# A change to a kernel

A Trainium2 kernel in Tile for eight cores. Each change is traced through the code before it is run; then its result is given, and at the end why.

## The inputs

From the reference program:

~~~python
D_MODEL = 1024
BATCH = 1
SEQ = 512
DEPTH = 2
CHUNK = 64
N_HEADS_M = 4
DH_M = 256
W_M = N_HEADS_M * DH_M
CONV_W = 4
N_HEADS_A = 8
DH_A = 128
W_A = N_HEADS_A * DH_A
N_HEADS_IDX = 8
DH_IDX = 64
IDX_W_SCALE = (N_HEADS_IDX ** -0.5) * (DH_IDX ** -0.5)
TOPK_MAX = 256
Q_BLOCK = 128
D_FF = 2816
ROPE_THETA = 10000.0
EPS = 1e-6
NEG = -1e30
FORGET_BIAS_LO = 3.0
FORGET_BIAS_HI = 6.0
SPLITS = (W_M, W_M, W_M, W_M, N_HEADS_M, N_HEADS_M, W_A, DH_A, DH_A,
          N_HEADS_IDX * DH_IDX, N_HEADS_IDX, DH_IDX, D_MODEL, D_MODEL)
N_IN = sum(SPLITS)
OFF_F = 4 * W_M + N_HEADS_M
kernel_name = 'hybrid_mlstm_dsa_sandwich_block'
_drawn_inputs = setup_float32
def setup_float32(seed: int = 0) -> dict:
    key = jax.random.key(0)
    ks = jax.random.split(key, 16)
    def nrm(k, shape, scale):
        return jax.random.normal(k, shape, jnp.float32) * scale
    def gain(k, shape):
        return 1.0 + 0.05 * jax.random.normal(k, shape, jnp.float32)
    b_in = nrm(ks[6], (DEPTH, N_IN), 0.02)
    b_in = b_in.at[:, OFF_F:OFF_F + N_HEADS_M].add(
        jnp.linspace(FORGET_BIAS_LO, FORGET_BIAS_HI, N_HEADS_M, dtype=jnp.float32))
    return {
        'x': nrm(ks[0], (BATCH, SEQ, D_MODEL), 1.0),
        'norm_mix_pre': gain(ks[1], (DEPTH, D_MODEL)),
        'norm_mix_post': gain(ks[2], (DEPTH, D_MODEL)),
        'norm_ffn_pre': gain(ks[3], (DEPTH, D_MODEL)),
        'norm_ffn_post': gain(ks[4], (DEPTH, D_MODEL)),
        'w_in': nrm(ks[5], (DEPTH, D_MODEL, N_IN), D_MODEL ** -0.5),
        'b_in': b_in,
        'conv_qk': nrm(ks[7], (DEPTH, CONV_W, 2 * W_M), CONV_W ** -0.5),
        'norm_mlstm_head': gain(ks[8], (DEPTH, W_M)),
        'norm_idx_k': gain(ks[9], (DEPTH, DH_IDX)),
        'w_branch_mlstm': nrm(ks[10], (DEPTH, W_M, D_MODEL), W_M ** -0.5),
        'w_branch_attn': nrm(ks[11], (DEPTH, W_A, D_MODEL), W_A ** -0.5),
        'w_out': nrm(ks[12], (DEPTH, D_MODEL, D_MODEL), D_MODEL ** -0.5),
        'w_ffn_gate': nrm(ks[13], (DEPTH, D_MODEL, D_FF), D_MODEL ** -0.5),
        'w_ffn_up': nrm(ks[14], (DEPTH, D_MODEL, D_FF), D_MODEL ** -0.5),
        'w_ffn_down': nrm(ks[15], (DEPTH, D_FF, D_MODEL), D_FF ** -0.5),
    }
def setup_float32(seed=0):
    import zlib
    import numpy as np
    out = dict(_drawn_inputs(seed))
    spreads = {}
    factors = {}
    for name, (base, spread) in spreads.items():
        noise = np.random.default_rng([zlib.crc32(name.encode()), seed]).standard_normal(out[name].shape)
        drawn = base * np.exp(spread * noise) if base else spread * noise
        out[name] = __import__('jax').numpy.asarray(drawn.astype(out[name].dtype))
    for name, factor in factors.items():
        out[name] = (out[name] * factor).astype(out[name].dtype)
    return out
def setup_inputs():
    return {k: jnp.asarray(v).astype(jnp.bfloat16) for k, v in setup_float32(0).items()}
~~~

## The kernel

This version passes the check below. Parts that the changes do not touch are left out, as marked.

~~~python
import contextlib
import math
import numpy as np
import ml_dtypes
import concourse.bass as bass
from concourse import mybir
from concourse.replica_groups import get_cc_xor_peer_info
BF = mybir.dt.bfloat16
F32 = mybir.dt.float32
ALU = mybir.AluOpType
ACTF = mybir.ActivationFunctionType
AX = mybir.AxisListType
G8 = [list(range(8))]
S = 512
DEPTH = 2
EPS = 1e-6
NEG = -1e30
OFF_MQ, OFF_MK, OFF_MV, OFF_MO = 0, 1024, 2048, 3072
OFF_IF = 4096
OFF_AQ = 4104
OFF_AK = 5128
OFF_GM = 5968
KVW = 840
IDX_W_SCALE = (8 ** -0.5) * (64 ** -0.5)
C8 = ("core_a", "core_b", "hbm")
CH = [q * 2 + j for j in range(2) for q in range(4)]
def input_shard_spec():
    return {
        "x": (None, C8, None),
        "w_ffn_gate": (None, None, C8),
        "w_ffn_up": (None, None, C8),
        "w_ffn_down": (None, C8, None),
    }
def _rope_table(dim):
    half = dim // 2
    inv = 10000.0 ** (-np.arange(half, dtype=np.float32) / np.float32(half))
    ang = np.arange(S, dtype=np.float32)[:, None] * inv[None, :].astype(np.float32)
    c, s = np.cos(ang).astype(np.float32), np.sin(ang).astype(np.float32)
    return np.concatenate([c, c], 1), np.concatenate([-s, s], 1)
def kernel(tc, ins, outs):
# ... lines 41 to 51 left out
        np.roll(eye, 64, axis=0),
# ... lines 53 to 62 left out
    NB = bf_np.shape[1]
# ... lines 64 to 67 left out
        for kh in range(2):
# ... lines 69 to 82 left out
    ):
        def psum(name, shape=(128, 512)):
            return pp.tile(list(shape), F32, name=name, tag="acc")
        def psum_t(shape, dt, name):
            return pt.tile(shape, dt, name=name, tag="tr")
        def f32w(name, shape=(128, 512)):
            return tp.tile(list(shape), F32, name=name, tag="f32w", bufs=5)
        tiles_of, dgs_of = {}, {}
        def small(name, shape, dt=F32, bufs=2):
            tiles_of[name] = t_ = tp.tile(list(shape), dt, name=name, tag=name, bufs=bufs)
            return t_
        def act_set(name):
            tc.keep_in_program_order(nc.scalar.preload_act_table_set(name))
        def warm(n, w=384):
            for _ in range(n):
                tc.keep_in_program_order(nc.tensor.matmul(idle[:, 0:w], lhsT=EYE, rhs=bc[:, 0:w], start=True, stop=True))
        EXP_SET = "exp_and_others"
        class InOrder:
            def __init__(self, eng):
                self.eng, self.last = eng, None
            def __getattr__(self, name):
                def issue(*a, **k):
                    with contextlib.ExitStack() as st:
                        if self.last is not None:
                            st.enter_context(tc.issue_after(self.last))
                        r = getattr(self.eng, name)(*a, **k)
                    self.last = r.ins
                    return r
                return issue
        pool, stream = InOrder(nc.gpsimd), InOrder(nc.sync)
        MANUAL = {mybir.EngineType.PE, mybir.EngineType.Activation, mybir.EngineType.DVE}
        LN_SET, RSQ_SET, SILU_SET = "natural_log_exp_and_others", "abs_reciprocal_sqrt_and_small", "silu_and_others"
        def exchange(dst, src, pattern, gather, stream):
            with tc.collective(replica_groups=G8, shared_outs=[dst], sems=1, stream=stream) as cc:
                (recv,) = cc.sems
                kw = dict(repeat=pattern) if gather else dict(rearrange=pattern)
                cc.remote_dma_broadcast_einops(dst, src, remote_sem=recv, **kw)
                cc.wait_inc(recv, 16, acquire=[dst])
        def pair_exchange(dst, src, stream):
            with tc.collective(replica_groups=G8, shared_outs=[dst], sems=1, stream=stream) as cc:
                (recv,) = cc.sems
                for arm in tc.SwitchCoreId([mybir.EngineType.Pool], n=128):
                    peer = get_cc_xor_peer_info(arm.logical, 1, node_id_4=arm.node_id_4)
                    cc.remote_dma(dst, src, remote_sem=recv, pid=peer.peer_pid, routing_id=peer.peer_routing_id, dma_engine_mask=peer.peer_dma_mask)
                cc.wait_inc(recv, 16, acquire=[dst])
        def load(dst, src):
            stream.dma_start(out=dst, in_=src)
        def load_cols(dst, src, step):
            for k in range(0, dst.shape[1], step):
                load(dst[:, k:k + step, :], src[:, k:k + step, :])
        x_in = tp.tile([64, 1024], BF, name="x_in", tag="f32w", bufs=5)
        load(x_in[:], ins["x"][0])
        bc = cp.tile([128, NB], BF, name="bc")
        blk = lambda i: bc[:, i * 128:(i + 1) * 128]
        EYE, ONES1024, ONES, ONES256, HEYE = (blk(i) for i in range(5))
        SEL = [blk(5), blk(6)]
        ROLL = blk(7)
        CAT, SAT = bc[:, 1024:1536], bc[:, 1536:2048]
        nc.scalar.dma_start(out=bc[:, 0:384], in_=bf_d[:, 0:384])
        idle = pw.tile([128, 512], F32, name="idle", tag="idle")
        grow = cp.tile([48, 128], BF, name="grow")
        rope = cp.tile([128, 384], F32, name="rope")
        CI, SI, CA, SA = rope[:, 0:64], rope[:, 64:128], rope[:, 128:256], rope[:, 256:384]
        nik_all = cp.tile([64, DEPTH, 64], BF, name="nik_all")
# ... lines 147 to 150 left out
        brow = cp.tile([1, DEPTH, KVW + 8], BF, name="brow")
        nc.scalar.dma_start(out=grow[0:16, :], in_=ins["norm_mix_pre"][:, :].rearrange("l (c p) -> (l c) p", p=128))
        fc = cp.tile([128, 576], F32, name="fc")
        gpost = cp.tile([128, DEPTH, 256], BF, name="gpost")
        TOKQ = fc[:, 448:576]
        EYEF, SELQ, TRIM, SWAP = fc[:, 0:128], fc[:, 128:192], fc[:, 192:320], fc[:, 320:448]
        NORMS = ("norm_mix_pre", "norm_ffn_pre", "norm_ffn_post")
        def indexer_weights(l):
            wl = ins["w_in"][l].rearrange("(k p) c -> p k c", p=128)
            w_kv = wp.tile([128, 8, KVW + 8], BF, name="w_kv")
            load_cols(w_kv[:, :, 256:KVW], wl[:, :, OFF_AK + 256:OFF_AK + KVW], 1)
            load(w_kv[:, :, KVW:KVW + 8], wl[:, :, OFF_IF:OFF_IF + 8])
            return w_kv
# ... lines 164 to 167 left out
        sel = cp.tile([4, 129], F32, name="sel")
        adm = cp.tile([128, 256], F32, name="adm")
        selb = cp.tile([4, 128], BF, name="selb")
        selc = cp.tile([36, 1], BF, name="selc")
        rowB = cp.tile([36, 512], BF, name="rowB")
        kcs = cp.tile([64, DEPTH, 128], F32, name="kcs")
        NP = 30
        prow = cp.tile([32, 128], BF, name="prow")
        pcol = cp.tile([128, NP], F32, name="pcol")
        gcol = cp.tile([128, 48], F32, name="gcol")
        PR = {}
        epsc = cp.tile([128, 1], F32, name="epsc")
        nc.vector.memset(epsc[:], EPS)
        l16 = cp.tile([128, 1], F32, name="l16")
        nc.vector.memset(l16[:], math.log(16.0))
        leps = cp.tile([128, 1], F32, name="leps")
        nc.vector.memset(leps[:], math.log(EPS / 2))
        ones4 = cp.tile([4, 1], F32, name="ones4")
        nc.vector.memset(ones4[:], 1.0)
        def key_tables(l_, eng):
            n_ = nik_all[:, l_, :]
            eng.tensor_tensor(out=kcs[:, l_, 0:64], in0=CI[0:64], in1=n_, op=ALU.mult)
            eng.tensor_tensor(out=kcs[:, l_, 64:96], in0=SI[0:64, 0:32], in1=n_[:, 32:64], op=ALU.mult)
            eng.tensor_tensor(out=kcs[:, l_, 96:128], in0=SI[0:64, 32:64], in1=n_[:, 0:32], op=ALU.mult)
        pid = nc.sync.partition_id()
        def more_constants():
            load(fc[:, 0:192], f32_d[:, 0:192])
            load(rope[0:64, 128:384], rope_d[bass.ds(pid * 64, 64), 128:384])
        def late_constants(part):
            if part == 0:
                load(sel[:], sel_d[bass.ds(pid, 1), :, :].rearrange("o a b -> (o a) b"))
                for h in range(2):
                    load(adm[h * 64:(h + 1) * 64, :], adm_d[bass.ds(pid, 1), h, :].broadcast_to([64, 256]))
                return
            if part == 1:
                load(bc[:, 896:NB], bf_d[:, 896:NB])
                return
            load(nmh[:], ins["norm_mlstm_head"][:, bass.ds(pid * 128, 128)].rearrange("l p -> p l"))
            load(bc[:, 384:896], bf_d[:, 384:896])
            load(fc[:, 192:576], f32_d[:, 192:576])
        def late_rows():
            return [(gpost[q * 32:(q + 1) * 32], ins["norm_mix_post"][:, q * 256:(q + 1) * 256].unsqueeze(0).broadcast_to([32, DEPTH, 256])) for q in range(4)] + [
                (grow[i * 16:(i + 1) * 16, :], ins[NORMS[i]][:, :].rearrange("l (c p) -> (l c) p", p=128)) for i in range(1, 3)]
        def interleave(small_, big):
            for i in range(max(len(small_), len(big))):
                for part in (small_, big):
                    if i < len(part):
                        load(*part[i])
# ... lines 216 to 233 left out
        def param_cols():
            ppr = psum_t([128, NP], BF, "ppr")
            nc.tensor.transpose(ppr[:], prow[0:NP, :], EYE[0:NP, 0:NP])
            nc.scalar.copy(out=pcol[:], in_=ppr[:])
        nmh = cp.tile([128, DEPTH], BF, name="nmh")
        gcol0 = cp.tile([128, 16], F32, name="gcol0")
        def gain_cols(dst, n, copy=nc.vector.tensor_copy):
            pg_ = psum_t([128, n], BF, "pgc")
            nc.tensor.transpose(pg_[:], grow[0:n, :], EYE[0:n, 0:n])
            copy(out=dst[:].rearrange("p (n j q) -> p n j q", j=2, q=4), in_=pg_[:].rearrange("p (n q j) -> p n j q", j=2, q=4))
        def gain(i, l):
            r = i * 16 + l * 8
            src = gcol0 if i == 0 else gcol
            return src[:, r:r + 8].unsqueeze(2).broadcast_to([128, 8, 32])
        def col(*key):
            return pcol[:, PR[key]:PR[key] + 1]
        xT = [ap.tile([128, 8, 32], F32, name=f"xT{hf}") for hf in range(2)]
# ... lines 251 to 253 left out
        for hf in range(2):
# ... lines 255 to 257 left out
        def square(src, hf):
            sq = small(f"sq{hf}", [128, 8, 32], BF, 1)
            nc.scalar.activation(out=sq[:], in_=src, func=ACTF.Square)
            return sq
        def inv_rms(sq, hf):
            pr = psum_t([128, 32], F32, "pr")
            for kk in range(8):
                nc.tensor.matmul(pr[:], lhsT=ONES1024, rhs=sq[:, kk, :], start=kk == 0, stop=kk == 7)
            rs = small(f"rs{hf}", [128, 32], F32, 1)
            nc.scalar.activation(out=rs[:], in_=pr[:], func=ACTF.Abs_reciprocal_sqrt, bias=epsc[:])
            return rs[:].unsqueeze(1).broadcast_to([128, 8, 32])
        def norm_in(zT, hf, g_post):
            sq = square(zT, hf)
            zg = small(f"zg{hf}", [128, 8, 32], F32, 1)
            nc.vector.tensor_tensor(out=zg[:], in0=zT, in1=g_post, op=ALU.mult)
            return zg, sq
        def norm_add(zg, sq, hf, dst):
            rs = inv_rms(sq, hf)
            nc.vector.tensor_tensor(out=zg[:], in0=zg[:], in1=rs, op=ALU.mult)
            nc.vector.tensor_tensor(out=dst, in0=xT[hf][:], in1=zg[:], op=ALU.add)
        def rope_apply(dst, src, Ct, St, n, d, P0, P1, name, eng=nc.vector):
            h = d // 2
            a = tp.tile([128, n, d], F32, name=f"ra{name}", tag=f"ra{n}_{d}")
            b = tp.tile([128, n, d], F32, name=f"rb{name}", tag=f"rb{n}_{d}")
            P = P1 - P0
            cb = Ct[P0:P1].unsqueeze(1).broadcast_to([P, n, d])
            eng.tensor_tensor(out=a[P0:P1], in0=src, in1=cb, op=ALU.mult)
            s1 = St[P0:P1, 0:h].unsqueeze(1).broadcast_to([P, n, h])
            s2 = St[P0:P1, h:d].unsqueeze(1).broadcast_to([P, n, h])
            eng.tensor_tensor(out=b[P0:P1, :, 0:h], in0=src[:, :, h:d], in1=s1, op=ALU.mult)
            eng.tensor_tensor(out=b[P0:P1, :, h:d], in0=src[:, :, 0:h], in1=s2, op=ALU.mult)
            eng.tensor_tensor(out=dst, in0=a[P0:P1], in1=b[P0:P1], op=ALU.add)
        hT = ap.tile([128, 8, 64], BF, name="hT")
        hTlo = ap.tile([128, 8, 64], BF, name="hTlo")
        def layer_pre(l, hf, h_all, zT_fn=None, g_post=None):
            hp_ = ap.tile([128, 8, 32], BF, name=f"hp{hf}")
# ... lines 294 to 314 left out
        def gathered(name):
            return ap.tile([128, 2, 8, 8, 32], BF, name=name, tag="h_all")
        def squares():
            return [wp.tile([128, 8, 1024], BF, name=n_) for n_ in ("w_bm", "w_ba", "w_o")]
# ... lines 319 to 321 left out
        for hf in (0, 1, 0, 1):
            next(pre[hf], None)
        for l in range(DEPTH):
# ... lines 325 to 331 left out
            w_m = w_m1 if l else wp.tile([128, 8, 512], BF, name="w_m", tag="w_m")
            def load_m(i, o):
                load_cols(w_m[:, :, i * 128:(i + 1) * 128], wl[:, :, bass.ds(o + pid * 128, 128)], 2)
# ... lines 335 to 337 left out
            w_ag = w_ag1 if l else wp.tile([128, 8, 384], BF, name="w_ag", tag="w_ag")
            w_aq, w_g = w_ag[:, :, 0:128], w_ag[:, :, 128:384]
            def load_square(w_, src, k0=0, k1=8, l=l):
                for k in range(k0, k1):
                    for c in range(2):
                        load(w_[:, k, c * 512:(c + 1) * 512], src[l, k * 128:(k + 1) * 128, c * 512:(c + 1) * 512])
            def load_late():
                if l == 0:
                    late_constants(1)
                load_m(2, OFF_MV)
                if l == 0:
                    late_constants(2)
                load_m(3, OFF_MO)
                for i in range(2):
                    load_cols(w_g[:, :, i * 128:(i + 1) * 128], wl[:, :, bass.ds(OFF_GM + i * 1024 + pid * 128, 128)], 2)
            def load_ffn():
                w_f2 = wp.tile([128, 8, 704], BF, name="w_f2", tag="w_m")
                w_fg, w_fu = w_f2[:, :, 0:352], w_f2[:, :, 352:704]
                load_cols(w_fg, ins["w_ffn_gate"][l].rearrange("(k p) c -> p k c", p=128), 1)
                load_cols(w_fu, ins["w_ffn_up"][l].rearrange("(k p) c -> p k c", p=128), 1)
                w_fd = wp.tile([128, 3, 1024], BF, name="w_fd", tag="w_ag")
                for kt in range(3):
                    r = 128 if kt < 2 else 96
                    for c in range(2):
                        load(w_fd[:r, kt, c * 512:(c + 1) * 512], ins["w_ffn_down"][l, kt * 128:kt * 128 + r, c * 512:(c + 1) * 512])
                return w_f2, w_fd
            def own_mm(dst, w, c0, c1, n, idx=False):
                srcs = [hT] + ([hTlo] if (hp and idx) else [])
                for si, src in enumerate(srcs):
                    for kk in range(8):
                        for g, c in enumerate((c0, c1)):
                            nc.tensor.matmul(dst[g * 64:(g + 1) * 64], lhsT=src[:, kk, :], rhs=w[:, CH[kk], c:c + n], start=si == 0 and kk == 0, stop=False)
                for g, c in enumerate((c0, c1)):
                    nc.tensor.matmul(dst[g * 64:(g + 1) * 64], lhsT=ones_row[:, 0:64], rhs=brow[0:1, l, c:c + n], start=False, stop=True)
            def proj(name, w, c0, ps_=None, k0=0, k1=8):
                ps_ = ps_ or psum(name)
                for kk in range(k0, k1):
                    nc.tensor.matmul(ps_[:], lhsT=w[:, CH[kk], c0:c0 + 128], rhs=h_all[:, :, :, kk, :], start=kk == 0, stop=kk == 7)
                return ps_[:].rearrange("p (h r t) -> p h r t", h=2, t=32)
            def proj_part(ps_, w, c0, hf, k0=0, k1=8):
                for kk in range(k0, k1):
                    nc.tensor.matmul(ps_[:, hf * 256:(hf + 1) * 256], lhsT=w[:, CH[kk], c0:c0 + 128], rhs=h_all[:, hf, :, kk, :], start=kk == 0, stop=kk == 7)
            def tokens(ps_):
                return ps_[:].rearrange("p (h r t) -> p h r t", h=2, t=32)
            def nat(t_):
                return t_.rearrange("p (r h t) -> p h r t", h=2, t=32)
            qkT = ap.tile([128, 2, 2, 512], BF, name="qkT", tag="qkT")
            pres = {}
            def conv_weights(l_, i):
                dg = small(f"dg{i}", [128, 4, 128], BF, 1)
                for j in range(4):
                    c_ = col(("cq", "ck")[i], l_, j)
                    if l_ == 0:
                        nc.scalar.activation(out=dg[:, j, :], in_=EYE, func=ACTF.Copy, scale=c_)
                    else:
                        pool.tensor_scalar_mul(out=dg[:, j, :], in0=EYE, scalar1=c_)
                dgs_of[l_, i] = dg
            def qk_evac(i, pq):
                pre = small("pre", [128, 516], BF)
                nc.gpsimd.memset(pre[:, 0:4], 0.0)
                nc.scalar.activation(out=nat(pre[:, 4:516]), in_=pq, func=ACTF.Identity, bias=col(("mq", "mk")[i], l, 0))
                pres[i] = pre
            def qk_conv(i):
                dg, pre = dgs_of[l, i], pres[i]
                pc = psum("pc")
                for j in range(4):
                    nc.tensor.matmul(pc[:], lhsT=dg[:, j, :], rhs=pre[:, 1 + j:513 + j], start=j == 0, stop=j == 3)
                nc.scalar.activation(out=qkT[:, 0, i, :], in_=pc[:], func=ACTF.Silu)
# ... lines 406 to 432 left out
            ki4 = tp.tile([64, 4, 64], BF, name="ki4")
# ... lines 434 to 445 left out
            NK = 2 if hp else 1
# ... lines 447 to 449 left out
            kip = tp.tile([128, 2, 64], BF, name="kip")
            nc.scalar.copy(out=kip[:, 0:NK], in_=ptk[:, 0:NK])
            kv_all = ap.tile([128, 4, 8, 64], BF, name="kv_all", tag="kv_all")
# ... lines 453 to 468 left out
            if hp:
                qir = tp.tile([128, 4, 64], F32, name="qir", tag="qir")
                rope_apply(qir[:], piq[:, 0:256].rearrange("p (n d) -> p n d", n=4), CI, SI, 4, 64, 0, 128, "qi")
                qi2 = tp.tile([128, 4, 2, 64], BF, name="qi2")
                nc.vector.tensor_copy(out=qi2[:, :, 0, :], in_=qir[:])
                nc.vector.tensor_tensor(out=qi2[:, :, 1, :], in0=qir[:], in1=qi2[:, :, 0, :], op=ALU.subtract)
            else:
                qi2 = tp.tile([128, 2, 2, 64], BF, name="qi2")
# ... lines 477 to 480 left out
            wsel = tp.tile([128, 4, 64], F32 if hp else BF, name="wsel")
# ... lines 482 to 488 left out
            if_all = ap.tile([4, 2, 8, 64], F32, name="if_all", tag="if_all")
            exchange(if_all[:], ifp[:], "R p j t -> S p j R t", True, "if")
            NQ = qi2.shape[1]
            def key_value():
                pkv = psum("pkv")
                own_mm(pkv[:, 0:128], w_kv, 0, 128, 128)
                return pkv
            def key_rope(pkv):
                kf = tp.tile([64, 128], F32, name="kf", tag="qir")
                nc.scalar.copy(out=kf[:], in_=pkv[0:64, 0:128])
                kv_tok = tp.tile([128, 128], BF, name="kv_tok")
                nc.scalar.copy(out=kv_tok[64:128, :], in_=pkv[64:128, 0:128])
                rope_apply(kv_tok[0:64, :].unsqueeze(1), kf[:].unsqueeze(1), CA, SA, 1, 128, 0, 64, "k", pool)
                return kv_tok
            qiT = tp.tile([128, 4, 128], BF, name="qiT")
# ... lines 504 to 514 left out
            def half_biases():
                pool.tensor_scalar_mul(out=bo2[:, 4:5], in0=col("aq", l, 0), scalar1=128 ** -0.5)
                pool.tensor_scalar_mul(out=bo2[:, 0:1], in0=col("mo", l, 0), scalar1=0.5)
                pool.tensor_scalar_mul(out=bo2[:, 2:3], in0=col("gm", l, 0), scalar1=0.5)
                pool.tensor_scalar_mul(out=bo2[:, 3:4], in0=col("ga", l, 0), scalar1=0.5)
# ... lines 520 to 523 left out
            rowA = ap.tile([4, 2, 512], F32, name="rowA", tag="zp0")
            rowM = ap.tile([4, 512], F32, name="rowM", tag="Mb")
            rowC = ap.tile([4, 2, 512], BF, name="rowC")
# ... lines 527 to 530 left out
            def decay_rows():
                pool.tensor_tensor(out=rowC[:, 0, :], in0=rowM[:], in1=rowA[:, 0, :], op=ALU.subtract)
                pool.tensor_tensor(out=rowA[:, 1, :], in0=ir, in1=rowA[:, 0, :], op=ALU.subtract)
                pool.tensor_copy(out=rowB[0:4, :], in_=rowA[:, 1, :])
                pool.tensor_tensor(out=rowB[32:36, :], in0=rowA[:, 1, :], in1=rowB[0:4, :], op=ALU.subtract)
            def floor_rows():
                pool.tensor_tensor(out=rowA[:, 1, :], in0=rowA[:, 0, :], in1=rowC[:, 0, :], op=ALU.add)
# ... lines 538 to 541 left out
            def head_sum(j):
                for kh in range(2):
                    nc.tensor.matmul(psS[kh * 64:(kh + 1) * 64, 0:256], lhsT=wsel[:, j, :], rhs=rls[j][:, kh * 256:(kh + 1) * 256], start=j == 0, stop=j == 3)
            for j in range(4):
# ... lines 546 to 555 left out
                rl = f32w("rl") if hp else tp.tile([128, 512], BF, name="rl", tag="f32w", bufs=5)
# ... lines 557 to 569 left out
            sc = ap.tile([128, 256], F32, name="sc")
            nc.vector.tensor_tensor(out=sc[:], in0=psS[:, 0:256], in1=adm[:], op=ALU.add)
            wk = ap.tile([128, 256], F32, name="wk")
            top = ap.tile([128, 128], F32, name="top")
# ... lines 574 to 599 left out
            kvp = tp.tile([128, 2, 64], BF, name="kvp")
# ... lines 601 to 608 left out
            Mb = ap.tile([128, 512], F32, name="Mb", tag="Mb")
            nc.scalar.activation(out=Mb[:], in_=pM[:], func=ACTF.Identity, bias=l16[:])
            Md = ap.tile([128, 4, 128], F32, name="Md", tag="Md")
# ... lines 612 to 617 left out
            aqb = tp.tile([128, 512], BF, name="aqb", tag="aqb")
# ... lines 619 to 622 left out
            acol = small("acol", [128, 4])
            nc.scalar.copy(out=acol[:], in_=pa[:])
            nc.scalar.activation(out=rowC[:, 1, :], in_=rowA[:, 1, :], func=ACTF.Exp, scale=-2.0, bias=leps[0:4])
            prl = psum("prl")
            nc.tensor.matmul(prl[:], lhsT=ROLL, rhs=aqb[:], start=True, stop=True)
            aq1 = tp.tile([128, 512], BF, name="aq1", tag="aq1")
            pool.tensor_tensor(out=aq1[:], in0=aqb[:], in1=CAT, op=ALU.mult)
            aq2 = tp.tile([128, 512], BF, name="aq2")
            nc.scalar.copy(out=aq2[:], in_=prl[:])
            pool.tensor_tensor(out=aq2[:], in0=aq2[:], in1=SAT, op=ALU.mult)
            qa = ap.tile([128, 8, 64], BF, name="qa")
            pool.tensor_tensor(out=qa[:].rearrange("p s t -> p (s t)"), in0=aq1[:], in1=aq2[:], op=ALU.add)
            q_all = ap.tile([128, 8, 64], BF, name="q_all")
            exchange(q_all[:], qa[:], "R p S t -> S p R t", False, "q")
            pvf = proj("pvf", w_m, 256)
            sTs, dws = {}, {}
            def ml_decay(st):
                W = 512 - st * 128
                dw = f32w("dw")
                nc.scalar.activation(out=dw[:, 0:128], in_=Md[:, st, :], func=ACTF.Exp, scale=-1.0, bias=acol[:, st:st + 1])
                if W > 128:
                    nc.scalar.activation(out=dw[:, 128:W], in_=Mb[:, st * 128 + 128:512], func=ACTF.Exp, scale=-1.0, bias=acol[:, st:st + 1])
                dws[st] = dw
            def ml_score(st):
                W = 512 - st * 128
                pS = psum("pS")
                for d in range(2):
                    nc.tensor.matmul(pS[:, 0:W], lhsT=qkT[:, d, 1, st * 128:(st + 1) * 128], rhs=qkT[:, d, 0, st * 128:512], start=d == 0, stop=d == 1)
                sb = small("sb", [128, 512], BF)
                nc.scalar.copy(out=sb[:, 0:W], in_=pS[:, 0:W])
                sT = small("sT", [128, 512], BF, 4)
                pool.tensor_tensor(out=sT[:, 0:W], in0=sb[:, 0:W], in1=dws[st][:, 0:W], op=ALU.mult)
                sTs[st] = sT
            acc = {}
            def ml_sum(st):
                W = 512 - st * 128
                if st == 0:
                    acc["n"], acc["d"] = psum("pn"), idle
                sT = sTs[st]
                nc.tensor.matmul(acc["n"][:, st * 128:512], lhsT=vt[:, st, :], rhs=sT[:, 0:W], start=st == 0, stop=st == 3)
                nc.tensor.matmul(acc["d"][:, st * 128:512], lhsT=ONES, rhs=sT[:, 0:W], start=st == 0, stop=st == 3)
            vA = ap.tile([128, 4, 128], BF, name="vA")
            def attn_v():
                pva = psum_t([128, 4, 128], BF, "pva")
                for j in range(4):
                    nc.tensor.transpose(pva[:, j, :], kv_all[:, 1, 2 * j:2 * j + 2, :], EYE)
                return pva
            def den_floor():
                pem = psum("pem")
                nc.tensor.matmul(pem[:], lhsT=selb[:], rhs=rowC[:, 1, :], start=True, stop=True)
                return pem
            gps = {}
            def gate_mm(i, w_, c0, k0, k1):
                if k0 == 0:
                    gps[i] = psum("pg")
                for kk in range(k0, k1):
                    nc.tensor.matmul(gps[i][:], lhsT=w_[:, CH[kk], c0:c0 + 128], rhs=h_all[:, :, :, kk, :], start=kk == 0, stop=kk == 7)
            def gate_src(i):
                return gps[i][:].rearrange("p (h r t) -> p h r t", h=2, t=32)
            gp = ap.tile([128, 8, 2, 64], BF, name="gp")
            def gate_act(i):
                gth = f32w("gth")
                nc.scalar.activation(out=nat(gth[:]), in_=gate_src(i), func=ACTF.Tanh, scale=0.5, bias=bo2[:, 2 + i:3 + i])
                return gth
            def gate_half(i, gth):
                pool.tensor_scalar(out=gp[:, :, i, :], in0=gth[:].rearrange("p (s t) -> p s t", s=8), scalar1=0.5, scalar2=0.5, op0=ALU.mult, op1=ALU.add)
            og = ap.tile([128, 512], F32, name="og")
            def output_gate():
                nc.scalar.activation(out=nat(og[:]), in_=gate_src("o"), func=ACTF.Tanh, scale=0.5, bias=bo2[:, 0:1])
            def output_half():
                pool.tensor_scalar(out=og[:], in0=og[:], scalar1=1.0, scalar2=bo2[:, 1:2], op0=ALU.add, op1=ALU.mult)
            pool.tensor_scalar_mul(out=bo2[:, 1:2], in0=nmh[:, l:l + 1], scalar1=0.5)
            ml_decay(0)
            ml_decay(1)
            gate_mm("o", w_m, 384, 0, 4 if l == 0 else 8)
            vf = tp.tile([128, 512], BF, name="vf", tag="vf")
            nc.scalar.activation(out=nat(vf[:]), in_=pvf, func=ACTF.Identity, bias=col("mv", l, 0))
            ml_decay(2)
            ml_decay(3)
            pvt = psum_t([128, 4, 128], BF, "pvt")
            for t in range(4):
                nc.tensor.transpose(pvt[:, t, :], vf[:, t * 128:(t + 1) * 128], EYE)
            vt = ap.tile([128, 4, 128], BF, name="vt")
            if l > 0:
                output_gate()
            nc.scalar.copy(out=vt[:], in_=pvt[:])
            ml_score(0)
            ml_score(1)
            if l > 0:
                gate_mm(0, w_g, 0, 0, 4)
            else:
                gate_mm("o", w_m, 384, 4, 5)
            psw = psum_t([128, 128], F32, "psw")
            nc.tensor.matmul(psw[:], lhsT=SWAP, rhs=top[:], start=True, stop=True)
            mm2 = tp.tile([128, 128], F32, name="mm2")
            nc.vector.scalar_tensor_tensor(out=mm2[:], in0=psw[:], scalar=-1e29, in1=top[:, ::-1], op0=ALU.max, op1=ALU.max)
            thr = small("thr", [128, 1])
            nc.vector.tensor_reduce(out=thr[:], in_=mm2[:], axis=AX.X, op=ALU.min)
            mb = ap.tile([128, 256], BF, name="mb")
            nc.vector.tensor_scalar(out=mb[:], in0=sc[:], scalar1=thr[:], scalar2=NEG, op0=ALU.is_lt, op1=ALU.mult)
            if l == 0:
                gate_mm("o", w_m, 384, 5, 8)
                output_gate()
            for st in range(2, 4):
                ml_score(st)
            pva = attn_v()
            nc.vector.tensor_copy(out=vA[:], in_=pva[:])
            output_half()
            if l > 0:
                gate_mm(0, w_g, 0, 4, 6)
            PT = [ap.tile([128, 4, 2, 128], BF, name=f"PT{a}") for a in range(2)]
            haT = [ap.tile([128, 4, 64], BF, name=f"haT{a}") for a in range(2)]
            pls, pes = {}, {}
            def attn_logits(g):
                pl = psum("pl")
                for kh in range(2):
                    c = slice(kh * 256, (kh + 1) * 256)
                    nc.tensor.matmul(pl[:, c], lhsT=q_all[:, 2 * g:2 * g + 2, :], rhs=kT[:, c], start=True, stop=False)
                    nc.tensor.matmul(pl[:, c], lhsT=SEL[kh], rhs=mb[:], start=False, stop=True)
                pls[g] = pl
            def attn_exp(g):
                pl = pls[g]
                nb = small("nb", [128, 1], F32, 4)
                nc.vector.tensor_reduce(out=nb[:], in_=pl[:], axis=AX.X, op=ALU.max, negate=True)
                pe = small("pe", [128, 512], BF, 4)
                sm = small("sm", [128, 1], F32, 4)
                nc.scalar.activation(out=pe[:], in_=pl[:], func=ACTF.Exp, bias=nb[:], accum_out=sm[:])
                pes[g] = (pe, sm)
            def attn_scale(g):
                pe, sm = pes[g]
                ri = small("ri", [128, 1])
                nc.vector.reciprocal(out=ri[:], in_=sm[:])
                nc.vector.tensor_scalar_mul(out=pe[:], in0=pe[:], scalar1=ri[:])
            def attn_transpose(g):
                t_ = psum_t([128, 4, 128], BF, "PTp")
                for s_ in range(4):
                    nc.tensor.transpose(t_[:, s_, :], pes[g][0][:, s_ * 128:(s_ + 1) * 128], EYE)
                nc.vector.tensor_copy(out=PT[g // 2][:, :, g % 2, :], in_=t_[:])
            def attn_pv(a):
                pho = psum("pho")
                for st in range(4):
                    nc.tensor.matmul(pho[:, 0:256], lhsT=vA[:, st, :], rhs=PT[a][:, st, :, :], start=st == 0, stop=st == 3)
                nc.vector.tensor_copy(out=haT[a][:].rearrange("p k t -> p (k t)"), in_=pho[:, 0:256])
            for g in range(4):
                attn_logits(g)
            if l > 0:
                gate_mm(0, w_g, 0, 6, 8)
            attn_exp(0)
            attn_exp(1)
            attn_exp(2)
            attn_scale(0)
            attn_exp(3)
            for st in range(4):
                ml_sum(st)
            pn, pd = acc["n"], acc["d"]
            attn_scale(1)
            attn_transpose(0)
            un = tp.tile([128, 512], BF, name="un", tag="vf")
            nc.scalar.copy(out=un[:], in_=pn[:])
            usp = ap.tile([128, 8, 2, 64], BF, name="usp", tag="aq2")
            pool.tensor_tensor(out=usp[:, :, 0, :], in0=og[:].rearrange("p (r t) -> p r t", t=64), in1=un[:].rearrange("p (r t) -> p r t", t=64), op=ALU.mult)
            p2 = f32w("p2")
            nc.scalar.activation(out=p2[:], in_=pd[:], func=ACTF.Square, scale=math.sqrt(EPS / 2))
            attn_scale(2)
            gi, gc = (0, 0) if l == 0 else (1, 128)
            gate_mm(gi, w_g, gc, 0, 2)
            attn_transpose(1)
            attn_scale(3)
            pem = den_floor()
            d2 = tp.tile([128, 512], BF, name="d2", tag="aqb")
            nc.vector.tensor_tensor(out=d2[:], in0=p2[:], in1=pem[:], op=ALU.max)
            sqn = tp.tile([128, 512], BF, name="sqn", tag="aq1")
            nc.scalar.activation(out=sqn[:], in_=pn[:], func=ACTF.Square)
            gate_mm(gi, w_g, gc, 2, 6)
            attn_transpose(2)
            attn_transpose(3)
            pq2 = psum("pq2")
            nc.tensor.matmul(pq2[:], lhsT=ONES256, rhs=sqn[:], start=True, stop=False)
            nc.tensor.matmul(pq2[:], lhsT=EYE, rhs=d2[:], start=False, stop=True)
            nc.scalar.copy(out=usp[:, :, 1, :], in_=pq2[:].rearrange("p (r t) -> p r t", t=64))
            us_all = ap.tile([128, 8, 2, 64], BF, name="us_all")
            exchange(us_all[:], usp[:], "R p S e t -> S p R e t", False, "u")
            gate_mm(gi, w_g, gc, 6, 8)
            gate_half(0, gate_act(0))
            if l == 0:
                gate_mm(1, w_g, 128, 0, 8)
            gate_half(1, gate_act(1))
            attn_pv(0)
            attn_pv(1)
            g_all = ap.tile([128, 8, 2, 64], BF, name="g_all")
            exchange(g_all[:], gp[:], "R p S g t -> S p R g t", False, "g")
            act_set(RSQ_SET)
            if l == 0:
                key_tables(1, pool)
                gain_cols(gcol, 48, nc.scalar.copy)
            def quarter_mm(pb, w_, src, k0=0, k1=8):
                for k in range(k0, k1):
                    lhs, row = src(k)
                    for q in range(4):
                        nc.tensor.matmul(pb[q * 32:(q + 1) * 32, 0:256], lhsT=lhs, rhs=w_[:, row, q * 256:(q + 1) * 256], start=k == 0, stop=k == 7, tile_position=(0, q * 32))
                return pb
            gv = g_all[:].rearrange("p (q j) g t -> p g j q t", j=2)
            yT = [ap.tile([128, 8, 32], BF, name=f"yT{hf}") for hf in range(2)]
            pbs = {}
            def branch_mm(hf, bi, k0=0, k1=8):
                ts = slice(hf * 32, (hf + 1) * 32)
                if k0 == 0:
                    pbs[hf, bi] = psum("pb")
                if bi == 0:
                    quarter_mm(pbs[hf, bi], w_bm, lambda k: (um[hf][:, k // 2, k % 2, :], k), k0, k1)
                else:
                    quarter_mm(pbs[hf, bi], w_ba, lambda k: (haT[k // 4][:, k % 4, ts], k), k0, k1)
            def branch_gate(hf, bi, first):
                ts = slice(hf * 32, (hf + 1) * 32)
                br = small("br", [128, 256], BF)
                nc.scalar.copy(out=br[:], in_=pbs[hf, bi][:, 0:256])
                yield
                tb = psum_t([128, 2, 128], BF, "tb")
                for j in range(2):
                    nc.tensor.transpose(tb[:, j, :], br[:, j * 128:(j + 1) * 128], EYE)
                tv = tb[:].rearrange("p j (q t) -> p j q t", q=4)
                yv = yT[hf][:].rearrange("p (j q) t -> p j q t", j=2)
                if first:
                    nc.vector.tensor_tensor(out=yv, in0=tv, in1=gv[:, bi, :, :, ts], op=ALU.mult)
                else:
                    y2 = small("y2", [128, 2, 4, 32], BF)
                    nc.vector.tensor_tensor(out=y2[:], in0=tv, in1=gv[:, bi, :, :, ts], op=ALU.mult)
                    nc.vector.tensor_tensor(out=yv, in0=yv, in1=y2[:], op=ALU.add)
            f_all = gathered("f_all")
            def mixer_out(hf):
                pz = psum("pz")
                for k0 in (0, 4):
                    quarter_mm(pz, w_o, lambda k: (yT[hf][:, k, :], CH[k]), k0, k0 + 4)
# ... lines 856 to 858 left out
                ssq = small("ssq", [128, 1])
                nc.scalar.activation(out=br[:], in_=pz[:, 0:256], func=ACTF.Square, accum_out=ssq[:])
                yield
                ptq = psum_t([128, 1], F32, "ptq")
                nc.tensor.matmul(ptq[:], lhsT=TOKQ, rhs=ssq[:], start=True, stop=True)
                rst = small("rst", [128, 1])
                nc.scalar.activation(out=rst[:], in_=ptq[:], func=ACTF.Abs_reciprocal_sqrt, bias=epsc[:])
                nc.vector.scalar_tensor_tensor(out=br[:], in0=pz[:, 0:256], scalar=rst[:], in1=gpost[:, l, :], op0=ALU.mult, op1=ALU.mult)
                yield
                tz = psum_t([128, 2, 128], BF, "tz")
                for j in range(2):
                    nc.tensor.transpose(tz[:, j, :], br[:, j * 128:(j + 1) * 128], EYE)
                nc.vector.tensor_tensor(out=xT[hf][:], in0=xT[hf][:], in1=tz[:].rearrange("p j (q t) -> p (j q) t", q=4), op=ALU.add)
                xg = small(f"xg{hf}", [128, 8, 32], F32, 1)
                pool.tensor_tensor(out=xg[:], in0=xT[hf][:], in1=gain(1, l), op=ALU.mult)
# ... lines 874 to 876 left out
                fp = ap.tile([128, 8, 32], BF, name=f"fp{hf}")
                nc.vector.tensor_tensor(out=fp[:], in0=xg[:], in1=rs, op=ALU.mult)
                exchange(f_all[:, hf], fp[:], "R p k t -> S p R k t", True, f"f{hf}")
            branch_mm(0, 1)
            branch_mm(1, 1)
            sv = us_all[:, :, 1, :].rearrange("p (h e) t -> p h e t", e=2)
            tot = tp.tile([128, 4, 64], F32, name="tot")
            nc.vector.tensor_tensor(out=tot[:], in0=sv[:, :, 0, :], in1=sv[:, :, 1, :], op=ALU.add)
            nc.scalar.activation(out=tot[:], in_=tot[:], func=ACTF.Abs_reciprocal_sqrt)
            um = [ap.tile([128, 4, 2, 32], BF, name=f"um{hf}") for hf in range(2)]
            for hf in range(2):
                ts = slice(hf * 32, (hf + 1) * 32)
                nc.vector.tensor_tensor(out=um[hf][:], in0=us_all[:, :, 0, ts].rearrange("p (h e) t -> p h e t", e=2), in1=tot[:, :, ts].unsqueeze(2).broadcast_to([128, 4, 2, 32]), op=ALU.mult)
            bg = {(hf, bi): branch_gate(hf, bi, bi == 1) for hf in range(2) for bi in range(2)}
            next(bg[0, 1])
            branch_mm(0, 0)
            next(bg[0, 1], None)
            next(bg[0, 0])
            branch_mm(1, 0, 0, 2)
# ... lines 896 to 916 left out
            gT = [ap.tile([128, 3, 256], BF, name=f"gT{hf}", tag=("Mb", "Md")[hf]) for hf in range(2)]
            def ffn_up(hf):
                def up_mm(ps, c0, m, p0, t0, tn):
                    for kk in range(8):
                        nc.tensor.matmul(ps[p0:p0 + m, 0:tn], lhsT=w_f2[:, CH[kk], c0:c0 + m], rhs=f_all[:, hf, t0 // 32:(t0 + tn) // 32, kk, :], start=kk == 0, stop=kk == 7, tile_position=(0, p0))
                def glu(ps_g, ps_u, pg, pu, m, po, ft, t0, tn):
                    sg = f32w("sg", (128, 256))
                    nc.scalar.activation(out=sg[po:po + m, 0:tn], in_=ps_g[pg:pg + m, 0:tn], func=ACTF.Silu)
                    nc.vector.tensor_tensor(out=gT[hf][po:po + m, ft, t0:t0 + tn], in0=sg[po:po + m, 0:tn], in1=ps_u[pu:pu + m, 0:tn], op=ALU.mult)
                for ft in range(2):
                    pgf, puf = psum("pgf"), psum("puf")
                    up_mm(pgf, ft * 128, 128, 0, 0, 256)
                    up_mm(puf, 352 + ft * 128, 128, 0, 0, 256)
                    glu(pgf, puf, 0, 0, 128, 0, ft, 0, 256)
                pa_, pb_ = psum("pgf"), psum("puf")
                for kk in range(8):
                    for g in range(2):
# ... lines 934 to 942 left out
            z_alls = [ap.tile([128, 8, 8, 32], BF, name=f"z_all{hf}", tag=("qkT" if hf == 0 else "kv_all")) for hf in range(2)]
            def ffn_down(hf):
                zp = ap.tile([128, 8, 8, 32], BF, name=f"zp{hf}", tag=f"zp{hf}")
                for kp in range(4):
                    last = hf == 1 and kp == 3
                    pdn = psum("pdn")
                    for i in range(2):
                        if last and i == 1:
                            pdn2 = psum("pdn")
                        kk = 2 * kp + i
                        for kt in range(3):
# ... lines 954 to 957 left out
                    if last:
                        nc.vector.tensor_copy(out=dst[:, 0:1], in_=src[:, 0:1])
                        nc.scalar.copy(out=dst[:, 1:2], in_=pdn2[:].rearrange("p (k s t) -> p k s t", k=2, t=32)[:, 1:2])
                    elif kp % 2 == 0:
                        nc.vector.tensor_copy(out=dst, in_=src)
                    else:
                        nc.scalar.copy(out=dst, in_=src)
                if hf and l + 1 < DEPTH:
                    w_ag1 = wp.tile([128, 8, 384], BF, name="w_ag", tag="w_ag")
                    nc.scalar.copy(out=w_m1[:, 0, 128:129], in_=zp[:, 7, 7, 31:32])
                    load_cols(w_m1[:, :, 128:256], wn[:, :, bass.ds(OFF_MK + pid * 128, 128)], 2)
                    load_cols(w_ag1[:, :, 0:128], wn[:, :, bass.ds(OFF_AQ + pid * 128, 128)], 2)
                exchange(z_alls[hf][:], zp[:], "R p S k t -> S p R k t", False, f"z{hf}")
                return w_ag1 if hf and l + 1 < DEPTH else None
            def ffn_zT(hf):
                warm(2 * hf)
                pz2 = psum("pz2")
                for r in range(8):
                    nc.tensor.matmul(pz2[:, 0:256], lhsT=HEYE, rhs=z_alls[hf][:, r, :, :], start=r == 0, stop=r == 7)
                return pz2[:, 0:256].rearrange("p (k t) -> p k t", t=32)
# ... lines 978 to 982 left out
            if l + 1 < DEPTH:
                w_m1 = wp.tile([128, 8, 512], BF, name="w_m", tag="w_m")
# ... lines 985 to 994 left out
            else:
# ... lines 996 to 999 left out
                for hf in range(2):
                    zg, sq = zsq[hf]
                    xb = tp.tile([128, 8, 32], BF, name=f"xb{hf}", tag=f"xg{hf}")
# ... lines 1003 to 1010 left out
                    x_all = ap.tile([128, 8, 256], BF, name=f"x_all{hf}", tag=f"zp{hf}")
# ... lines 1012 to 1017 left out
~~~

## The check

Each version is built for the chip and then run in the instruction-level simulator with its race detector on. The run must end, and the outputs must be finite and agree with the reference within bounds. A version can fail by a data race, a semaphore race, a deadlock, NaN or inf, wrong values, a read of memory that it has not written, or a refusal by the build. The simulator fills memory that was never written with NaN and refuses most reads of bytes that still belong to an earlier tile. Tile gives a tile its slot at its first write; tiles of one tag take their slots in the order in which the code first writes them, while other ready work may be reordered; a deadlock over slots is found when the kernel is built.

## Change 1, to the kernel above

~~~diff
--- before.py
+++ after.py
@@ -709,44 +709,29 @@
             ml_score(0)
             ml_score(1)
             if l > 0:
+                ml_score(2)
+                ml_score(3)
                 gate_mm(0, w_g, 0, 0, 4)
-            else:
-                gate_mm("o", w_m, 384, 4, 5)
-            psw = psum_t([128, 128], F32, "psw")
-            nc.tensor.matmul(psw[:], lhsT=SWAP, rhs=top[:], start=True, stop=True)
-            mm2 = tp.tile([128, 128], F32, name="mm2")
-            nc.vector.scalar_tensor_tensor(out=mm2[:], in0=psw[:], scalar=-1e29, in1=top[:, ::-1], op0=ALU.max, op1=ALU.max)
-            thr = small("thr", [128, 1])
-            nc.vector.tensor_reduce(out=thr[:], in_=mm2[:], axis=AX.X, op=ALU.min)
-            mb = ap.tile([128, 256], BF, name="mb")
-            nc.vector.tensor_scalar(out=mb[:], in0=sc[:], scalar1=thr[:], scalar2=NEG, op0=ALU.is_lt, op1=ALU.mult)
-            if l == 0:
-                gate_mm("o", w_m, 384, 5, 8)
-                output_gate()
-            for st in range(2, 4):
-                ml_score(st)
-            pva = attn_v()
-            nc.vector.tensor_copy(out=vA[:], in_=pva[:])
-            output_half()
-            if l > 0:
-                gate_mm(0, w_g, 0, 4, 6)
             PT = [ap.tile([128, 4, 2, 128], BF, name=f"PT{a}") for a in range(2)]
             haT = [ap.tile([128, 4, 64], BF, name=f"haT{a}") for a in range(2)]
             pls, pes = {}, {}
             def attn_logits(g):
-                pl = psum("pl")
+                pls[g] = psum("pl")
+                nc.tensor.matmul(pls[g][:], lhsT=q_all[:, 2 * g:2 * g + 2, :], rhs=kT, start=True, stop=True)
+            def attn_mask():
+                pmk = psum("pmk")
                 for kh in range(2):
-                    c = slice(kh * 256, (kh + 1) * 256)
-                    nc.tensor.matmul(pl[:, c], lhsT=q_all[:, 2 * g:2 * g + 2, :], rhs=kT[:, c], start=True, stop=False)
-                    nc.tensor.matmul(pl[:, c], lhsT=SEL[kh], rhs=mb[:], start=False, stop=True)
-                pls[g] = pl
+                    nc.tensor.matmul(pmk[:, kh * 256:(kh + 1) * 256], lhsT=SEL[kh], rhs=mb[:], start=True, stop=True)
+                mk = ap.tile([128, 512], BF, name="mk", tag="um0")
+                nc.scalar.copy(out=mk[:], in_=pmk[:])
+                return mk
             def attn_exp(g):
-                pl = pls[g]
+                lm = f32w("lm")
                 nb = small("nb", [128, 1], F32, 4)
-                nc.vector.tensor_reduce(out=nb[:], in_=pl[:], axis=AX.X, op=ALU.max, negate=True)
+                nc.vector.tensor_tensor_reduce(out=lm[:], in0=pls[g][:], in1=mk[:], scale=-1.0, scalar=3e38, op0=ALU.add, op1=ALU.min, accum_out=nb[:])
                 pe = small("pe", [128, 512], BF, 4)
                 sm = small("sm", [128, 1], F32, 4)
-                nc.scalar.activation(out=pe[:], in_=pl[:], func=ACTF.Exp, bias=nb[:], accum_out=sm[:])
+                nc.scalar.activation(out=pe[:], in_=lm[:], func=ACTF.Exp, scale=-1.0, bias=nb[:], accum_out=sm[:])
                 pes[g] = (pe, sm)
             def attn_scale(g):
                 pe, sm = pes[g]
@@ -763,10 +748,30 @@
                 for st in range(4):
                     nc.tensor.matmul(pho[:, 0:256], lhsT=vA[:, st, :], rhs=PT[a][:, st, :, :], start=st == 0, stop=st == 3)
                 nc.vector.tensor_copy(out=haT[a][:].rearrange("p k t -> p (k t)"), in_=pho[:, 0:256])
-            for g in range(4):
-                attn_logits(g)
-            if l > 0:
-                gate_mm(0, w_g, 0, 6, 8)
+            psw = psum_t([128, 128], F32, "psw")
+            nc.tensor.matmul(psw[:], lhsT=SWAP, rhs=top[:], start=True, stop=True)
+            mm2 = tp.tile([128, 128], F32, name="mm2")
+            nc.vector.scalar_tensor_tensor(out=mm2[:], in0=psw[:], scalar=-1e29, in1=top[:, ::-1], op0=ALU.max, op1=ALU.max)
+            thr = small("thr", [128, 1])
+            nc.vector.tensor_reduce(out=thr[:], in_=mm2[:], axis=AX.X, op=ALU.min)
+            mb = ap.tile([128, 256], BF, name="mb")
+            nc.vector.tensor_scalar(out=mb[:], in0=sc[:], scalar1=thr[:], scalar2=NEG, op0=ALU.is_lt, op1=ALU.mult)
+            if l == 0:
+                ml_score(2)
+                ml_score(3)
+            pva = attn_v()
+            nc.vector.tensor_copy(out=vA[:], in_=pva[:])
+            attn_logits(0)
+            attn_logits(1)
+            mk = attn_mask()
+            attn_logits(2)
+            attn_logits(3)
+            output_half()
+            if l == 0:
+                gate_mm("o", w_m, 384, 4, 8)
+                output_gate()
+            else:
+                gate_mm(0, w_g, 0, 4, 8)
             attn_exp(0)
             attn_exp(1)
             attn_exp(2)
@@ -797,9 +802,8 @@
             attn_transpose(2)
             attn_transpose(3)
             pq2 = psum("pq2")
-            nc.tensor.matmul(pq2[:], lhsT=ONES256, rhs=sqn[:], start=True, stop=False)
-            nc.tensor.matmul(pq2[:], lhsT=EYE, rhs=d2[:], start=False, stop=True)
-            nc.scalar.copy(out=usp[:, :, 1, :], in_=pq2[:].rearrange("p (r t) -> p r t", t=64))
+            nc.tensor.matmul(pq2[:], lhsT=ONES256, rhs=sqn[:], start=True, stop=True)
+            nc.vector.tensor_tensor(out=usp[:, :, 1, :], in0=pq2[:].rearrange("p (r t) -> p r t", t=64), in1=d2[:].rearrange("p (r t) -> p r t", t=64), op=ALU.add)
             us_all = ap.tile([128, 8, 2, 64], BF, name="us_all")
             exchange(us_all[:], usp[:], "R p S e t -> S p R e t", False, "u")
             gate_mm(gi, w_g, gc, 6, 8)
@@ -883,7 +887,7 @@
             tot = tp.tile([128, 4, 64], F32, name="tot")
             nc.vector.tensor_tensor(out=tot[:], in0=sv[:, :, 0, :], in1=sv[:, :, 1, :], op=ALU.add)
             nc.scalar.activation(out=tot[:], in_=tot[:], func=ACTF.Abs_reciprocal_sqrt)
-            um = [ap.tile([128, 4, 2, 32], BF, name=f"um{hf}") for hf in range(2)]
+            um = [ap.tile([128, 4, 2, 32], BF, name=f"um{hf}", tag=f"um{hf}") for hf in range(2)]
             for hf in range(2):
                 ts = slice(hf * 32, (hf + 1) * 32)
                 nc.vector.tensor_tensor(out=um[hf][:], in0=us_all[:, :, 0, ts].rearrange("p (h e) t -> p h e t", e=2), in1=tot[:, :, ts].unsqueeze(2).broadcast_to([128, 4, 2, 32]), op=ALU.mult)
~~~

### Trace

1. Hunks in order.
 - Hunk 1a: for `l > 0`, `ml_score(2)` and `ml_score(3)` move ahead of `gate_mm(0, w_g, 0, 0, 4)`. Tags "acc", `sb`, `sT`.
 - Hunk 1b: the `else: gate_mm("o", w_m, 384, 4, 5)` goes. The threshold block, `attn_v`, `output_half()` and the `l == 0` call of `output_gate()` leave this place.
 - Hunk 1c: `attn_logits` becomes one 512-column matmul per `g`. New `attn_mask` uses PSUM `pmk` (tag "acc") and SBUF `mk` [128, 512] BF under tag "um0".
 - Hunk 1d: `attn_exp` writes `lm` (tag "f32w", 5 slots) by `tensor_tensor_reduce`, and `Exp` now reads `lm` with scale -1.
 - Hunk 2: the threshold block, `ml_score(2..3)` for `l == 0`, `attn_v`, the logits and the mask come here. Then follow `output_half()` and the rest of the gates.
 - Hunk 3: the `d2` matmul in `pq2` becomes a Vector add into `usp[:, :, 1, :]`.
 - Hunk 4: `um` gets explicit tags "um0" and "um1".

2. Scores for layer 1. `sT` has 4 slots and st = 0, 1, 2, 3 takes one each. `sb` has 2, so `sb` of st = 2 waits for the pool multiply of st = 0, which the code issues earlier. All four `dws` are written by `ml_decay(0)` to `ml_decay(3)` before the first score. Closed by `ml_decay(3)`, printed above `pvt`.

3. The "acc" slots at layer 0. Can a tile wait on something later in the PE's stream? `gps["o"]` opens with `gate_mm("o", w_m, 384, 0, 4 if l == 0 else 8)` and now stays open over `pS` (st = 2, 3), `pl` 0, `pl` 1, `pmk`, `pl` 2 and `pl` 3. Including `pmk`, six tiles are named. The slot count stands in lines left out, so the test takes a small number, 4. Slots are then o, pl0, pl1, pmk. `pl` 2 takes the slot freed by `nc.scalar.copy(out=mk[:], in_=pmk[:])`, which needs only matmuls already issued. `pl` 3 needs `pl` 0 freed. Its only reader is now the Vector `tensor_tensor_reduce` of `attn_exp(0)`, which needs `pl` 0, `mk` and one f32w slot, and none of these needs `pl` 3. The gate's k = 4..7 matmuls come after `pl` 3, and `output_gate` frees slot o. No cycle appears even with 4 slots.

4. The f32w slots. Layer 0 holds dw0 to dw3 in four; `lm` 0 takes the fifth. `lm` 1 waits for dw0, read last by the pool multiply of `ml_score(0)`, already issued. `lm` 2 and `lm` 3 wait likewise for dw1 and dw2. `p2` is the next and waits likewise for dw3, then come the two `gth`, each after an `lm` whose reader is `Exp`. That `Exp` waits for nothing later than itself. Closed.

5. The mask's operands. The matmul with `SEL[kh]` and `mb` writes columns 0:256, then 256:512 of `pmk`, each with `start=True, stop=True`. Does the second start spoil the first half? The Trainium skill's PSUM page says the flag clears bits and not data, and neither half accumulates afterwards, so the first half stands. `mb` is written by `nc.vector.tensor_scalar(out=mb[:], ...)` above `attn_mask()`. Closed.

6. The fused reduce. `in0=pls[g][:]` is in PSUM and `in1=mk[:]` in SBUF, so the rule of at most one PSUM tensor input for the Vector engine holds. With scale -1, `lm` = -(logit + mask). The min gives -max in `nb`. `Exp` of `-lm + nb` is exp(x - max), the former value. -1e30 is near its bf16 value and stays far below any logit. An all-masked half changes nothing because the other columns decide. The start value 3e38 is above every negated entry. The bare `rhs=kT` depends on how `kT` is bound, which lines left out show, and is not guessed at.

7. Tag "um0". `mk` is 1024 bytes a partition and `um[0]` is 4*2*32*2 = 512 bytes, so the slot is sized by `mk`. At layer 0 `mk` is last read by `attn_exp(3)`, before `um[0]` is written. At layer 1 `mk` waits for the `branch_mm(0, 0)` of layer 0, already issued. Closed by the order of the text.

8. Hunk 3. `pq2` is PSUM and `d2` is SBUF, output BF in SBUF. `d2` is written by the Vector max above it. The view `"p (r t) -> p r t", t=64` gives [128, 8, 64] on `pq2` and `d2`, and `usp[:, :, 1, :]` is [128, 8, 64] too. The sum matches the old matmul with `EYE`. Closed.

9. The output gate. Who writes `og` before `output_half()` reads it? The helpers are:
 `nc.scalar.activation(out=nat(og[:]), in_=gate_src("o"), func=ACTF.Tanh, ...)` in `output_gate`, and
 `pool.tensor_scalar(out=og[:], in0=og[:], scalar1=1.0, scalar2=bo2[:, 1:2], ...)` in `output_half`.
 - Layer 1: `if l > 0: output_gate()` stands before the `vt` copy, and `output_half()` comes after `attn_logits(3)`. Order right.
 - Layer 0, old text: `gate_mm("o", w_m, 384, 5, 8)`, `output_gate()`, scores, `output_half()`. Order right.
 - Layer 0, new text: `attn_logits(3)`, `output_half()`, and only then `if l == 0: gate_mm("o", w_m, 384, 4, 8)` and `output_gate()`.
 The early call of `output_gate()` is under `l > 0`, so it does not run at layer 0.

10. Could a dependency put these two in the right order? Dependencies follow the traced accesses. `output_half()` is traced first, so the later Tanh gets a write-after-read and write-after-write edge behind it. `og = ap.tile([128, 512], F32, name="og")` is freshly made, and its default tag is its own name, so this is layer 0's first access of any kind. Between the creation and this call the printed lines hold no other writer of `og`. The omitted lines lie before its creation or after the call. Thus the pool instruction reads 2048 bytes a partition that nothing has written, on every schedule.

11. What follows if that read were let through? The Tanh overwrites all 512 columns, so `usp[:, :, 0, :]` would take tanh times `un`, without the +1 and the `bo2` factor. That would be finite and wrong. It comes after the unwritten read.

12. The other gates: gate 0 at layer 1 runs k = 0..3 then 4..7; gate "o" at layer 0 runs 0..3 then 4..7. Each k once, `start` at 0, `stop` at 7. `gate_mm(gi, w_g, gc, ...)` is unchanged. Closed.

13. Weighing. Slots, mask, fused reduce, tag "um0" and the `pq2` add all close. Step 9's fault is certain: at layer 0 `output_half()` reads `og` before any write of it. The wrong scaling of step 11 is second. Since the memory holds only the simulator's fill, the expected first report is the read of memory never written, with a NaN met on the way as the nearest other form.

Verdict before the run: it reads memory that it has not written, or goes out of bounds (chance of passing: 3 in 100).

### Result

The version read memory that it had not written, or went out of bounds.

~~~text
concourse.bass_interp.WorkerFailure: Worker process crashed during simulation: 4 (exit code 1), 5 (exit code 1), 6 (exit code 1)
Worker 4 raised RuntimeError: Attempt to read data for sbuf tensor og_856 (id: 99) accessed memory that's uninitialized
(The other workers' errors are in this exception's `raised`, and on stderr.)
~~~

## Trying a fix

Step 9 found this fault. The message's `og_856`, an SBUF tensor reported uninitialized by worker 4, is `og` of layer 0: `output_half()` reads it there ahead of `output_gate()`. The repair must place the Tanh's write before that read.

~~~diff
--- before.py
+++ after.py
@@ -767,5 +767,4 @@
             attn_logits(2)
             attn_logits(3)
-            output_half()
             if l == 0:
                 gate_mm("o", w_m, 384, 4, 8)
@@ -773,4 +772,5 @@
             else:
                 gate_mm(0, w_g, 0, 4, 8)
+            output_half()
             attn_exp(0)
             attn_exp(1)
~~~

At both layers the Tanh now writes all of `og` before the pool instruction scales it, and the product into `usp` still follows. The new risk is a cycle: the Tanh waits for the gate's last matmuls behind `pl` 3. With four "acc" slots that needs only `pl` 0's Vector read, `mk` and one f32w slot, none of which needs `og`. Values from the fused reduce are as yet unproved and remain the larger risk. Chance of passing: 87 in 100.

The patched version passed the check.

The run confirms the reordering: with `output_half()` after the gate block, the check passes, though the patched version was not run on a chip. The patch cures the fault and keeps every part of the change. It gives up only the early issue of the pool rescale. The number of "acc" slots stands in left-out lines, so the forecast's four remains an assumption. No other printed place needs the same repair.

## Why change 1 failed

Tile orders accesses as the code traces them, so a read traced before the first write of a fresh tile gets no producer, and the later write is held behind it. Before the change, layer 0 called `output_gate()` ahead of `output_half()` in the text, which protected these lines.

A chip would be harmed too, by the code's own order (not run): the pool would scale leftover bytes, the Tanh would overwrite them, and `usp[:, :, 0, :]` would carry the gate without its offset and gain.

The trace in hindsight. The forecast was right, and by the real cause; steps 9 and 10 decided it and hold. Step 3 is false in "Including `pmk`, six tiles are named": its own list, the gate tile, two `pS`, four `pl` and `pmk`, makes eight, and six is reached only by leaving out the two `pS`. Step 3 also assumed four "acc" slots, a guess at left-out lines. Step 6 left the binding of `kT` open. The patched version keeps the same logits, mask, slots and `pq2` add, so the simulator accepts those together; the chip is not settled by that.

To carry over. When calls to helpers that write or read one tile are moved, list its writers and readers in text order separately for each value of `l`, because a writer under `if l > 0` does nothing for layer 0.
